# Rework of the seven-product FFN gate/up stage: operand sums kept in fixed scratch tiles, products reordered, PSUM accumulation flags set per matmul

A Trainium2 kernel in Tile, reviewed for correctness before it was run.

## The reference

~~~python
import jax, jax.numpy as jnp
from jax import lax
import numpy as np
D_MODEL = 1024
BATCH = 1
SEQ = 128
DEPTH = 1
DEC_BATCH = 1
DEC_SEQ = 2048
PAST_LEN = 128
GRID_W = 64
N_DN_HEADS = 4
DN_HEAD_K = 128
DN_HEAD_V = 128
QK_WIDTH = N_DN_HEADS * DN_HEAD_K
DN_WIDTH = N_DN_HEADS * DN_HEAD_V
N_FOURIER_GROUPS = 4
FOURIER_GROUP = 128
FOURIER_WIDTH = N_FOURIER_GROUPS * FOURIER_GROUP
MIX_WIDTH = DN_WIDTH + FOURIER_WIDTH
N_DIR = 2
CONV_K = 3
CHUNK = 64
D_FF = -(-8 * D_MODEL // (3 * 256)) * 256
QKV_WIDTH = 2 * QK_WIDTH + DN_WIDTH
IN_SPLITS = [QKV_WIDTH, QKV_WIDTH + DN_WIDTH, QKV_WIDTH + DN_WIDTH + N_DIR * N_DN_HEADS,
             QKV_WIDTH + DN_WIDTH + 2 * N_DIR * N_DN_HEADS]
IN_COLS = QKV_WIDTH + DN_WIDTH + 2 * N_DIR * N_DN_HEADS + FOURIER_WIDTH
RMS_EPS = 1e-6
kernel_name = "hybrid_deltanet_fourier_diffusion_step"
def rmsnorm(x, g):
    xf = x.astype(jnp.float32)
    y = xf * lax.rsqrt(jnp.mean(xf * xf, axis=-1, keepdims=True) + RMS_EPS)
    return (y * g.astype(jnp.float32)).astype(x.dtype)
def l2norm(x):
    return x * lax.rsqrt(jnp.sum(x * x, axis=-1, keepdims=True) + 1e-6)
def short_conv(x, w):
    C = x.shape[-1]
    return lax.conv_general_dilated(x, w[:, None, :].astype(x.dtype), window_strides=(1,),
                                    padding=[(CONV_K // 2, CONV_K // 2)],
                                    dimension_numbers=('NWC', 'WIO', 'NWC'),
                                    feature_group_count=C)
def to_chunks(t):
    B, N = t.shape[:2]
    t = t.reshape(B, N // CHUNK, CHUNK, *t.shape[2:])
    return jnp.moveaxis(t, 2, 3)
def gated_delta_chunked(q, k, v, beta, log_a, s0):
    B, N, H, _ = q.shape
    DV = v.shape[-1]
    q, k, v, beta, log_a = map(to_chunks, (q, k, v, beta, log_a))
    g = jnp.cumsum(log_a, axis=-1)
    idx = jnp.arange(CHUNK)
    incl = idx[:, None] >= idx[None, :]
    strict = idx[:, None] > idx[None, :]
    decay = jnp.exp(jnp.where(incl, g[..., :, None] - g[..., None, :], -jnp.inf))
    kk = jnp.einsum('bnhik,bnhjk->bnhij', k, k)
    a_mat = jnp.where(strict, beta[..., :, None] * decay * kk, 0.0)
    eye = jnp.eye(CHUNK, dtype=q.dtype)
    rhs = jnp.concatenate([beta[..., None] * v, (beta * jnp.exp(g))[..., None] * k], axis=-1)
    sol = lax.linalg.triangular_solve(eye + a_mat, rhs, left_side=True, lower=True,
                                      unit_diagonal=True)
    u_v, w = sol[..., :DV], sol[..., DV:]
    aqk = jnp.einsum('bnhik,bnhjk->bnhij', q, k) * decay
    qg = q * jnp.exp(g)[..., None]
    g_last = g[..., -1:]
    kd = k * jnp.exp(g_last - g)[..., None]
    gl = jnp.exp(g_last[..., 0])
    xs = tuple(jnp.moveaxis(t, 1, 0) for t in (u_v, w, qg, aqk, kd, gl))
    def step(s, inp):
        u_v_c, w_c, qg_c, aqk_c, kd_c, gl_c = inp
        u = u_v_c - jnp.einsum('bhck,bhkv->bhcv', w_c, s)
        o = jnp.einsum('bhck,bhkv->bhcv', qg_c, s) + jnp.einsum('bhij,bhjv->bhiv', aqk_c, u)
        s = gl_c[..., None, None] * s + jnp.einsum('bhck,bhcv->bhkv', kd_c, u)
        return s, o
    s_end, o = lax.scan(step, s0, xs)
    o = jnp.moveaxis(jnp.moveaxis(o, 0, 1), 3, 2).reshape(B, N, H, DV)
    return o, s_end
def bidir_delta(q, k, v, beta, log_a, s0_f, s0_b):
    o_f, s_f = gated_delta_chunked(q, k, v, beta[:, :, 0], log_a[:, :, 0], s0_f)
    flip = lambda t: jnp.flip(t, axis=1)
    o_b, s_b = gated_delta_chunked(flip(q), flip(k), flip(v), flip(beta[:, :, 1]),
                                   flip(log_a[:, :, 1]), s0_b)
    return o_f + flip(o_b), s_f, s_b
def fourier_mix(f, w_fno, on_grid):
    B, N, _ = f.shape
    ff = f.astype(jnp.float32).reshape(B, N, N_FOURIER_GROUPS, FOURIER_GROUP)
    if on_grid:
        rows = N // GRID_W
        ff = ff.reshape(B, rows, GRID_W, N_FOURIER_GROUPS, FOURIER_GROUP)
        spec = jnp.fft.fftn(ff, axes=(1, 2, 4)).real
    else:
        spec = jnp.fft.fftn(ff, axes=(1, 3)).real
    spec = spec.reshape(B, N, N_FOURIER_GROUPS, FOURIER_GROUP) * (N * FOURIER_GROUP) ** -0.5
    out = jnp.einsum('bngc,gcd->bngd', spec, w_fno.astype(jnp.float32))
    return out.reshape(B, N, FOURIER_WIDTH).astype(f.dtype)
def trunk_layer(x, cond, s0_f, s0_b, on_grid, w_ada, b_ada, g_mix, w_in, w_conv, a_log,
                dt_bias, g_o, w_fno, w_out, g_ffn, w_gu, w_down):
    B, N, _ = x.shape
    mod = (jax.nn.silu(cond) @ w_ada + b_ada)[..., None, :]
    shift1, scale1, gate1, shift2, scale2, gate2 = jnp.split(mod, 6, axis=-1)
    h = rmsnorm(x, g_mix) * (1 + scale1) + shift1
    p = h @ w_in
    qkv, z, a_raw, b_raw, f = jnp.split(p, IN_SPLITS, axis=-1)
    qkv = jax.nn.silu(short_conv(qkv, w_conv)).astype(jnp.float32)
    q, k, v = jnp.split(qkv, [QK_WIDTH, 2 * QK_WIDTH], axis=-1)
    q = l2norm(q.reshape(B, N, N_DN_HEADS, DN_HEAD_K)) * DN_HEAD_K ** -0.5
    k = l2norm(k.reshape(B, N, N_DN_HEADS, DN_HEAD_K))
    v = v.reshape(B, N, N_DN_HEADS, DN_HEAD_V)
    beta = jax.nn.sigmoid(b_raw.astype(jnp.float32)).reshape(B, N, N_DIR, N_DN_HEADS)
    log_a = -jnp.exp(a_log.astype(jnp.float32)) * jax.nn.softplus(
        a_raw.astype(jnp.float32).reshape(B, N, N_DIR, N_DN_HEADS) + dt_bias.astype(jnp.float32))
    o, s_f, s_b = bidir_delta(q, k, v, beta, log_a, s0_f, s0_b)
    o = rmsnorm(o, g_o) * jax.nn.silu(z.astype(jnp.float32).reshape(B, N, N_DN_HEADS, DN_HEAD_V))
    mix = jnp.concatenate([o.reshape(B, N, DN_WIDTH).astype(x.dtype),
                           fourier_mix(f, w_fno, on_grid)], axis=-1)
    x = x + gate1 * (mix @ w_out)
    h2 = rmsnorm(x, g_ffn) * (1 + scale2) + shift2
    gt, up = jnp.split(h2 @ w_gu, 2, axis=-1)
    x = x + gate2 * ((jax.nn.silu(gt) * up) @ w_down)
    return x, s_f, s_b
def setup_inputs(seed: int = 0) -> dict:
    key = jax.random.key(seed)
    ks = jax.random.split(key, 24)
    nrm = lambda k, s, sc: jax.random.normal(k, s, jnp.float32) * sc
    L, D, H = DEPTH, D_MODEL, N_DN_HEADS
    state_shape = (DEC_BATCH, L, H, DN_HEAD_K, DN_HEAD_V)
    dt = jnp.exp(jax.random.uniform(ks[13], (L, N_DIR, H), jnp.float32,
                                    np.log(1e-3), np.log(1e-1)))
    return {
        "x_prompt": nrm(ks[0], (BATCH, SEQ, D), 1.0),
        "x_sample": nrm(ks[1], (DEC_BATCH, DEC_SEQ, D), 1.0),
        "c": nrm(ks[2], (DEC_BATCH, D), 1.0),
        "state_dn_fwd": nrm(ks[3], state_shape, DN_HEAD_K ** -0.5),
        "state_dn_bwd": nrm(ks[4], state_shape, DN_HEAD_K ** -0.5),
        "c_ctx": nrm(ks[5], (D,), 1.0),
        "w_ada": nrm(ks[6], (L, D, 6 * D), D ** -0.5),
        "b_ada": nrm(ks[7], (L, 6 * D), 0.02),
        "g_mix": 1.0 + nrm(ks[8], (L, D), 0.02),
        "w_in": nrm(ks[9], (L, D, IN_COLS), D ** -0.5),
        "w_conv": nrm(ks[10], (L, CONV_K, QKV_WIDTH), CONV_K ** -0.5),
        "a_log": jnp.log(jax.random.uniform(ks[11], (L, N_DIR, H), jnp.float32, 1.0, 16.0)),
        "dt_bias": dt + jnp.log(-jnp.expm1(-dt)),
        "g_o": 1.0 + nrm(ks[12], (L, DN_HEAD_V), 0.02),
        "w_fno": nrm(ks[14], (L, N_FOURIER_GROUPS, FOURIER_GROUP, FOURIER_GROUP), FOURIER_GROUP ** -0.5),
        "w_out": nrm(ks[15], (L, MIX_WIDTH, D), MIX_WIDTH ** -0.5),
        "g_ffn": 1.0 + nrm(ks[16], (L, D), 0.02),
        "w_gu": nrm(ks[17], (L, D, 2 * D_FF), D ** -0.5),
        "w_down": nrm(ks[18], (L, D_FF, D), D_FF ** -0.5),
        "g_final": 1.0 + nrm(ks[19], (D,), 0.02),
    }
def reference(x_prompt, x_sample, c, state_dn_fwd, state_dn_bwd, c_ctx, w_ada, b_ada, g_mix,
              w_in, w_conv, a_log, dt_bias, g_o, w_fno, w_out, g_ffn, w_gu, w_down, g_final):
    bp = x_prompt.shape[0]
    zero = jnp.zeros((bp, N_DN_HEADS, DN_HEAD_K, DN_HEAD_V), jnp.float32)
    hp, hs = x_prompt, x_sample
    new_f, new_b = [], []
    for l in range(DEPTH):
        w = (w_ada[l], b_ada[l], g_mix[l], w_in[l], w_conv[l], a_log[l], dt_bias[l], g_o[l],
             w_fno[l], w_out[l], g_ffn[l], w_gu[l], w_down[l])
        hp, s_f, s_b = trunk_layer(hp, c_ctx, zero, zero, False, *w)
        new_f.append(s_f)
        new_b.append(s_b)
        hs, _, _ = trunk_layer(hs, c, state_dn_fwd[:, l].astype(jnp.float32),
                               state_dn_bwd[:, l].astype(jnp.float32), True, *w)
    y_prompt = rmsnorm(hp, g_final)
    y_sample = rmsnorm(hs, g_final)
    new_state_fwd = jnp.stack(new_f, axis=1)
    new_state_bwd = jnp.stack(new_b, axis=1)
    return (y_prompt, y_sample, new_state_fwd, new_state_bwd)
_drawn_inputs = setup_inputs
def setup_inputs(seed=0):
    import zlib
    import numpy as np
    out = dict(_drawn_inputs(seed))
    spreads = {}
    factors = {'state_dn_fwd': 5.427, 'state_dn_bwd': 5.266, 'g_o': 8.0, 'g_ffn': 4.241, 'g_final': 2.797}
    for name, (base, spread) in spreads.items():
        noise = np.random.default_rng([zlib.crc32(name.encode()), seed]).standard_normal(out[name].shape)
        drawn = base * np.exp(spread * noise) if base else spread * noise
        out[name] = __import__('jax').numpy.asarray(drawn.astype(out[name].dtype))
    for name, factor in factors.items():
        out[name] = (out[name] * factor).astype(out[name].dtype)
    return out
~~~

## The kernel before

This version deadlocked:

~~~text
DeadlockException: Deadlock detected!
Tile x_f_17899 (needed by I-18483, InstDMACopy from kernel.py::1181) is waiting for a slot of tag 'h21h' of pool 'ffn_h' (bufs=1); all of that tag's slots are held by h2_14683.
Tile gf_17900 (needed by I-17901, InstDMACopy from kernel.py::1139) is waiting for a slot of tag 'h21l' of pool 'ffn_h' (bufs=1); all of that tag's slots are held by h2_14684.
Tile w_gu_14937 (needed by I-14938, InstDMACopy from kernel.py::1065) is waiting for a slot of tag 'st' of pool 'stage_d' (bufs=3); all of that tag's slots are held by w_gu_14794, w_gu_14796, w_gu_14935.
Tile S_14842 (needed by I-14843, InstTensorTensor from kernel.py::103) is waiting for a slot of tag 'S' (without tag= or offset=, a tile's tag is its name) of pool 'ffn_t' (bufs=2); all of that tag's slots are held by S_14821, S_14823.
If the tiles on a line above must be live at the same time, raise bufs= for their tag or give some of them another tag.
  line 1234, in kernel: with tile.TileContext(nc, schedule_with_timeline_sim=True) as tc:
~~~

Parts that the change does not touch are left out, as marked.

~~~python
from collections import deque
from contextlib import ExitStack, contextmanager
from functools import partial
from itertools import chain
import numpy as np
import concourse.bass as bass
import concourse.tile as tile
from concourse import mybir
F32 = mybir.dt.float32
F32R = mybir.dt.float32r
I32 = mybir.dt.int32
AF = mybir.ActivationFunctionType
ALU = mybir.AluOpType
PSUM = bass.MemoryType.PSUM
DRAM = bass.MemoryType.DRAM
P = 128
D = 1024
KT = D // P
NS = 2048
NP = 128
N = NS + NP
NT = N // P
CH = 64
NC = N // CH
H = 4
DFF = 2816
FT = DFF // P
EPS = 1e-6
FW = 528
BLK = 256
BW = BLK + 2
ORDER = [0, 7, 1, 6, 2, 5, 3, 4]
BLOCKS = [[16, 8, 7, 9, 6, 10], [5, 11, 4, 12, 3, 13], [2, 14, 1, 15, 0]]
FFN_AT = {t: n * P for n, t in enumerate(sum(BLOCKS, []))}
M = 6 * P
HM = M // 2
CONSTS = {}
def _consts():
    parts = {"all": [], "gates": [], "fourier": []}
    def put(group, name, m):
        CONSTS[name] = (group, sum(x.shape[1] for x in parts[group]), m.shape[1])
        parts[group].append(np.asarray(m, np.float64).astype(np.float32))
# ... lines 43 to 58 left out
    put("all", "mask_f", np.tile(np.where(c[None, :] >= c[:, None], 0.0, -1e30), (2, 1)))
    put("all", "mask_b", np.tile(np.where(c[None, :] <= c[:, None], 0.0, -1e30), (2, 1)))
# ... lines 61 to 66 left out
    put("fourier", "row_c", np.kron(np.cos(a32), np.eye(4)) * s)
    put("fourier", "row_ns", -np.kron(np.sin(a32), np.eye(4)) * s)
    put("fourier", "row_32", np.tile(np.concatenate([np.cos(a32), -np.sin(a32)], 1) * s, (4, 1)))
    a128 = 2 * np.pi * ((i[:, None] * i[None, :]) % P) / P
    put("fourier", "dft", np.concatenate([np.cos(a128), np.sin(a128)], 1))
    put("fourier", "ndft_s", -np.sin(a128))
    return {k: np.concatenate(v, 1) for k, v in parts.items()}
CONST_ARRAYS = _consts()
LANE_ID = np.tile(np.eye(CH, dtype=np.float32).reshape(1, 8, 1, 8, CH), (2, 1, 8, 1, 1)).reshape(P, 8, CH)
class K:
# ... lines 77 to 79 left out
    def fill(self, us):
        while us > 0 and self.pending:
            try:
                us -= next(self.pending[0])
# ... lines 84 to 88 left out
    def c(self, name):
        group, at, w = CONSTS[name]
        return self.cst[group][:, at:at + w]
    def load_consts(self, pool, group):
        t = pool.tile([P, CONST_ARRAYS[group].shape[1]], F32, name="const_" + group, bufs=1)
        self.nc.sync.dma_start(t, self.A["const_" + group])
        self.cst[group] = t
    def pool(self, ctx, name, bufs=1, side=None, **kw):
        return ctx.enter_context(self.tc.tile_pool(name=name, bufs=bufs, side=side, reuse_waits="tile", **kw))
    def mm(self, out, lhsT, rhs, start=True, stop=True):
        self.nc.tensor.matmul(out, lhsT=lhsT, rhs=rhs, start=start, stop=stop)
    def tr(self, out, in_):
        self.nc.tensor.transpose(out=out, in_=in_, identity=self.c("ident")[:in_.shape[0], :in_.shape[0]])
    def tt(self, out, a, b, op, eng=None):
        (eng or self.nc.vector).tensor_tensor(out=out, in0=a, in1=b, op=op)
    def ts(self, out, a, s1, op0, s2=None, op1=None, eng=None):
        kw = {} if op1 is None else {"op1": op1}
        (eng or self.nc.vector).tensor_scalar(out=out, in0=a, scalar1=s1, scalar2=s2, op0=op0, **kw)
    def stt(self, out, a, s, b, op0, op1):
        self.nc.vector.scalar_tensor_tensor(out=out, in0=a, scalar=s, in1=b, op0=op0, op1=op1)
    def act(self, out, in_, f=AF.Copy, **kw):
        self.nc.scalar.activation(out=out, in_=in_, func=f, **kw)
    def bank(self, tag):
        return self.ps.tile([P, 512], F32, tag=tag, name=tag, bufs=self.banks[tag])
    def split(self, hi, lo, src, eng=None, copy=None):
        if copy:
            copy.tensor_copy(hi, src)
        else:
            self.act(hi, src)
        self.tt(lo, src, hi.bitcast(F32), ALU.subtract, eng=eng)
    def rsqrt(self, out, x):
        nh = self.neg_half
# ... lines 121 to 123 left out
    def rstd(self, x, junk):
        ss = self.small.tile([P, 1], F32, tag="ss", name="ss", bufs=4)
        self.act(junk, x, AF.Square, accum_out=ss)
        self.ts(ss, ss, 1.0 / D, ALU.mult, EPS, ALU.add, eng=self.nc.gpsimd)
        r = self.small.tile([P, 1], F32, tag="rstd", name="rstd", bufs=4)
        self.rsqrt(r, ss)
        return r
    def build(self):
        tc = self.tc
        with ExitStack() as ctx:
            self.const = self.pool(ctx, "const", side="left")
            self.small = self.pool(ctx, "small", 2, side="left")
            self.dram = ctx.enter_context(tc.tile_pool(name="dram", bufs=1, space=DRAM))
# ... lines 137 to 141 left out
    def psum(self, *banks):
        self.banks = dict(zip(("m", "acc", "tr"), banks))
        with self.tc.tile_pool(name="ps", bufs=2, space=PSUM, reuse_waits="tile") as self.ps:
            yield
    def setup(self):
        nc, A, const = self.nc, self.A, self.const
        self.cst = {}
        cond = const.tile([P, KT, 2], F32, name="cond")
        nc.sync.dma_start(cond, A["condT"])
        cs = const.tile([P, KT, 2], F32, name="cs")
        self.act(cs, cond, AF.Silu)
        self.cs4 = const.tile([P, KT, 4], F32R, name="cs4")
        self.cs2 = const.tile([P, KT, 4], F32R, name="cs2")
# ... lines 155 to 158 left out
        self.neg_half = const.tile([P, 1], F32, name="neg_half")
        nc.gpsimd.memset(self.neg_half, -0.5)
        self.b_ada = const.tile([P, 48], F32, name="b_ada")
        nc.sync.dma_start(self.b_ada, A["b_adaT"])
        self.gains = const.tile([P, 2, KT], F32, name="gains")
        nc.sync.dma_start(self.gains, A["gainsT"])
        self.mod_cols = const.tile([P, 2, 2, KT, 2], F32, name="mod_cols")
        self.g_o = const.tile([P, 1], F32, name="g_o")
        nc.sync.dma_start(self.g_o, A["g_o"])
        self.wconv = const.tile([P, 12, 3], F32, name="wconv")
# ... lines 169 to 186 left out
    def mod_part(self, part, tiles, bank, *engs):
        nc, A = self.nc, self.A
        v = self.small.tile([P, KT, 4], F32, tag="modv", name="modv", bufs=1)
        for a in range(0, D, 512):
# ... lines 191 to 202 left out
            row = self.stage.tile([4, 512], F32, tag="st", name="row")
# ... lines 204 to 209 left out
        self.tt(v[:, :, 0:2], v[:, :, 0:2], v[:, :, 2:4], ALU.add)
        return v[:, :, 0:2], bias
    def ada_tiles(self):
        while True:
            raw = self.stage.tile([P, 2, 512], F32, tag="st", name="w_raw")
            for _ in range(2):
                w = self.stage.tile([P, 2, 512], F32R, tag="ada", name="w_ada", bufs=2)
# ... lines 217 to 224 left out
    def load_split(self, hi, lo, src, width, raw_p, tag, *engs):
        raw = raw_p.tile([P, width], F32, tag=tag, name="w_raw")
        self.nc.sync.dma_start(raw, src)
        self.split(hi[:, :width], lo[:, :width], raw, *engs)
    def norm(self, x, which, work):
        h = work.tile([P, KT, P], F32, tag="h", name="h")
        rstd = self.rstd(x, h.rearrange("p k t -> p (k t)"))
        xn = work.tile([P, D], F32, tag="sq", name="xn")
        for g in range(2):
            sl = slice(g * 512, (g + 1) * 512)
            self.act(xn[:, sl], x[:, sl], AF.Copy, scale=rstd)
        return xn, h
    def norm_T(self, xn, h, which, r, hi, lo):
        for g in range(2):
# ... lines 239 to 242 left out
            for j in range(4):
# ... lines 244 to 247 left out
                else:
                    self.act(h[:, k], ps[:, j * P:(j + 1) * P], AF.Identity, scale=a, bias=b)
            if hi is not None:
                ks = slice(g * 4, g * 4 + 4)
                self.split(hi[:, ks], lo[:, ks], h[:, ks])
# ... lines 253 to 260 left out
    def phase_ab(self):
        nc, A = self.nc, self.A
        with ExitStack() as left:
# ... lines 264 to 270 left out
            self.sets = [inv.tile([P, 2, 2, 4, 4, 2], F32, name=f"set{i}") for i in range(2)]
            self.setp = inv.tile([P, 2, 2, 2, 2], F32, name="setp")
# ... lines 273 to 279 left out
    def w_half(self, half):
        return [[self.wp.tile([P, 512], F32R, tag=f"w{half}{i}{k}", name="w_in") for k in range(KT)] for i in "hl"]
    def load_halves(self, w, col, *engs):
        for k in range(0, KT, 2):
            raw = self.stage.tile([P, 2, 512], F32, tag="st", name="w_raw")
# ... lines 285 to 289 left out
    def phase_a(self, wk):
        nc, A = self.nc, self.A
        self.ab = self.stage.tile([P, NT, 16], F32, name="ab", bufs=1)
        with ExitStack() as ctx:
            wp = self.pool(ctx, "wf", side="right")
            work = self.pool(ctx, "work_a", 2, side="right")
            def tiles():
                while True:
                    for hi, lo in zip(*self.w_half(0)):
                        yield hi, lo, self.hb.tile([P, 1, 512], F32, tag="hb", name="w_raw")
            qk = self.load_halves(wk, 512)
            for i, _ in enumerate(self.mod_columns(0, tiles(), "m")):
                if i % 8 == 4:
                    next(qk)
            wq = self.w_half(0)
            wh = [wp.tile([P, FW], F32R, name=f"wfh{k}") for k in range(KT)]
            wl = [wp.tile([P, FW], F32R, name=f"wfl{k}") for k in range(KT)]
            for k in range(KT):
                self.load_split(wh[k], wl[k], A["w_in"][k * P:(k + 1) * P, 2048:2048 + FW], FW, self.stage, "st")
            rest = self.ada_tiles(), "m", nc.gpsimd
            self.mod = chain(self.mod_columns(1, *rest), self.mod_gate(0, *rest), self.mod_gate(1, *rest))
            qk = chain(qk, self.load_halves(wq, 0))
            for n, t in enumerate([16] + list(range(16))):
                rows = slice(t * P, (t + 1) * P)
                x = work.tile([P, D], F32, tag="x", name="x")
                nc.sync.dma_start(x, A["x"][rows])
                hi = work.tile([P, KT, P], F32R, tag="hi", name="hi")
                lo = work.tile([P, KT, P], F32R, tag="lo", name="lo")
# ... lines 318 to 320 left out
                f = work.tile([P, 512], F32, tag="f", name="f")
                for a, b in ((0, 264), (264, FW)):
                    ps = self.bank("acc")
                    for k in range(KT):
                        self.mm(ps[:, :b - a], hi[:, k], wh[k][:, a:b], start=(k == 0), stop=False)
                        self.mm(ps[:, :b - a], hi[:, k], wl[k][:, a:b], start=False, stop=False)
                        self.mm(ps[:, :b - a], lo[:, k], wh[k][:, a:b], start=False, stop=(k == KT - 1))
                    if a == 0:
                        nc.vector.tensor_copy(self.ab[:, t], ps[:, :16])
# ... lines 330 to 334 left out
                if n == 8:
                    ahead = self.load_h(0)
        return wq, ahead
    def gates(self):
        nc, A, const = self.nc, self.A, self.const
        W = [P, 2, 2, NC]
        self.beta = self.stage.tile(W, F32, name="beta", bufs=1)
        self.g = self.stage.tile(W, F32, name="g", bufs=1)
        self.eg = const.tile(W, F32, name="eg")
        self.egs = const.tile(W, F32, name="egs")
        self.ed = const.tile(W, F32, name="ed")
        self.gl = const.tile([P, 2, 2, 2, NC], F32, name="gl")
        self.nsr = const.tile(W, F32, name="nsr")
        self.qs = const.tile([P, 2, NC], F32, name="qs")
        with ExitStack() as ctx:
            wk = self.pool(ctx, "work_g", side="right")
            self.load_consts(wk, "gates")
            t4 = lambda name: wk.tile([P, 4, NC], F32, name=name)
            gsc = wk.tile([P, 4, 2, NT, 2], F32, name="gsc")
            dtb = wk.tile([P, 4], F32, name="dtb")
            ea = wk.tile([P, 4], F32, name="ea")
# ... lines 356 to 371 left out
            ab = wk.tile([P, 2, 4, NC], F32, name="ab_abs")
# ... lines 373 to 396 left out
            ps, ps2 = self.bank("m"), self.bank("m")
            for d, n in enumerate("fb"):
                lad = lall[:, d * half:(d + 1) * half]
                self.mm(ps[:, d * half:(d + 1) * half], self.c(f"tri_{n}"), lad)
# ... lines 401 to 408 left out
            gr = wk.tile([half, 2, P], F32, name="gr")
# ... lines 410 to 418 left out
            dl = wk.tile([P, full], F32, name="dl")
            self.tt(dl, ps[:, 2 * full:3 * full], g, ALU.subtract)
            self.act(f1(self.ed), dl, AF.Exp)
    def load_h(self, n):
# ... lines 423 to 431 left out
        for k in range(KT):
            if n == 0:
                pair = []
                for l in range(2):
                    t = self.hb.tile([P, BW + NP], F32R, tag="hb", name="hb")
# ... lines 437 to 441 left out
            t = self.hb.tile([P, 2, BW], F32R, tag="hb", name="hb")
            nc.sync.dma_start(t.bitcast(F32), self.hT[:, :, k, start:start + BW].rearrange("l p t -> p l t"))
            tiles.append((t[:, 0], t[:, 1]))
        return tiles, segs, width
    def project(self, tiles, width, w, col):
        ps = self.bank("acc")
        o = ps[:, :width]
        for k in range(KT):
            hi, lo = tiles[k][0][:, :width], tiles[k][1][:, :width]
            wh, wl = (x[k][:, col:col + P] for x in w)
            self.mm(o, wh, hi, start=(k == 0), stop=False)
            self.mm(o, wh, lo, start=False, stop=False)
            self.mm(o, wl, hi, start=False, stop=(k == KT - 1))
        return ps
    def conv_silu(self, pool, ps, segs, n, silu):
        w = self.wconv
        width = segs[-1][0] + segs[-1][1] + segs[-1][3]
        raw = pool.tile([P, BW + NP], F32, tag="conv", name="conv_in")
        ys = [pool.tile([P, BLK], F32, tag="y", name="y", bufs=3) for _ in segs]
# ... lines 461 to 469 left out
    def qk_pass(self, work, wq, wk, ahead):
        nc, sets, setp = self.nc, self.sets, self.setp
        late = deque()
        for n, b in enumerate(ORDER):
# ... lines 474 to 480 left out
            def outs(q, slot):
                kqs[q].extend(work.tile([P, 4, 4, CH], F32, tag="kq", name="kq", bufs=3)
                              for _ in groups[len(kqs[q]):])
                return [t[:, :g[1], slot] for g, t in zip(groups, kqs[q])]
            order = [(q, h2, which) for q in range(2) for h2 in range(2) for which in (1, 0)]
            if n == 7:
                order.sort(key=lambda x: -x[2])
            left = [4, 4]
            for i, (q, h2, which) in enumerate(order):
# ... lines 490 to 492 left out
                if dTs is None:
                    dTs = [self.decays(work, *g[:2]) for g in groups]
                    ssks = [work.tile([P, 2, 4], F32, tag="ssk", name="ssk", bufs=3) for _ in groups]
# ... lines 496 to 514 left out
        while late:
            late.popleft()()
        return ahead
    def decays(self, work, c0, m):
        nc = self.nc
        dT = work.tile([P, 2, 4, 2, CH], F32, tag="dT", name="dT")
# ... lines 521 to 523 left out
        for q in range(2):
            w = [P, m, 2, CH]
            self.tt(dT[:, q, :m], dT[:, q, :m],
                    self.g[:, :, q, c0:c0 + m].rearrange("p d c -> p c d").unsqueeze(3).to_broadcast(w), ALU.subtract)
            self.tt(dT[:, q, :m], dT[:, q, :m], mask.unsqueeze(1).to_broadcast(w), ALU.add)
        if m < 4:
            for q in range(2):
                self.act(dT[:, q, :m], dT[:, q, :m], AF.Exp)
        else:
            self.act(dT, dT, AF.Exp)
        return dT
    def pair_products(self, work, n, c0, m, kq, dT, q, ssk):
        nc = self.nc
        kc = work.tile([P, 4, 2, CH], F32, tag="kc", name="kc", bufs=1)
        self.act(kc[:, :m], kq[:, :m, ::3])
        sq = work.tile([P, 4, 4, CH], F32, tag="sq", name="sq", bufs=1)
# ... lines 540 to 546 left out
        la = work.tile([P, 2, 4, 2, CH], F32, tag="la", name="la", bufs=1)
# ... lines 548 to 558 left out
        kt = work.tile([P, 4, P], F32, tag="kt", name="kt", bufs=1)
# ... lines 560 to 568 left out
    def scales(self, work, c0, m, st, ssk):
        nc = self.nc
        k1 = work.tile([P, 2, 4], F32, tag="k1", name="k1")
        self.ts(k1[:, :, :m], ssk[:, :, :m], 1e-6, ALU.add)
        rk = work.tile([P, 2, 4], F32, tag="rk", name="rk")
        self.rsqrt(rk[:, :, :m], k1[:, :, :m])
        r2 = work.tile([P, 2, 4], F32, tag="r2", name="r2")
        nc.vector.reciprocal(out=r2[:, :, :m], in_=k1[:, :, :m])
        cs = slice(c0, c0 + m)
        for d in range(2):
            s0, s1 = (st[:, i, d].rearrange("p c q -> p q c") for i in range(2))
            self.tt(s0, self.beta[:, d, :, cs], r2[:, :, :m], ALU.mult)
            self.tt(s1, self.beta[:, d, :, cs], rk[:, :, :m], ALU.mult)
            self.stt(self.nsr[:, d, :, cs], self.eg[:, d, :, cs], -1.0, rk[:, :, :m], ALU.mult, ALU.mult)
    def rows_of(self, pool, cols, dst):
# ... lines 584 to 586 left out
        r = pool.tile([P, P], F32, tag="rows", name="rows")
        self.nc.vector.tensor_copy(r[:m], ps[:m, :P])
        self.nc.sync.dma_start(dst, r[:m])
    def inv_input(self, raw, sc):
        pool = self.inv
        lt = pool.tile([P, CH, CH], F32, tag="inv_b", name="inv_b")
# ... lines 593 to 595 left out
        for a in range(0, CH, 16):
            r = slice(a, a + 16)
            self.tt(lt[b, r], raw[b, :, r].rearrange("p a b -> p b a"), sc[b, 0, r].unsqueeze(2).to_broadcast(w), ALU.mult)
            self.tt(lt[f, r], raw[f, r], sc[f, 0].unsqueeze(1).to_broadcast(w), ALU.mult)
        return lt
    def invert(self, s):
        nc, pool, st = self.nc, self.inv, self.sets[s]
        self.rows_of(pool, st.rearrange("p s d n c q -> p (s d n c q)"), self.srow_d[s].rearrange("s u x -> (s u) x"))
        sc = pool.tile([P, 2, CH], F32, tag="inv_s", name="inv_s")
        nc.sync.dma_start(sc, self.srow_d[s].rearrange("s u (h i) -> (u h) s i", h=2))
        raw = pool.tile([P, CH, CH], F32, tag="inv_a", name="inv_a")
# ... lines 607 to 611 left out
        tmp = pool.tile([P, 1024], F32, tag="inv_m", name="inv_m")
# ... lines 613 to 620 left out
        out = pool.tile([P, CH, CH], F32, tag="inv_a", name="inv_o")
# ... lines 622 to 630 left out
    def invert_prompt(self):
# ... lines 632 to 634 left out
        sc = pool.tile([P, 2, CH], F32, tag="inv_s", name="inv_s")
        tb = pool.tile([P, 8], F32, tag="inv_tb", name="inv_tb")
        raw = pool.tile([P, CH, CH], F32, tag="inv_a", name="inv_a")
        tp = self.tp_d.rearrange("d c q h j i -> d (c q h) j i")
        for d in range(2):
            for g in range(8):
# ... lines 641 to 648 left out
        tmp = pool.tile([P, 1024], F32, tag="inv_m", name="inv_m")
# ... lines 650 to 659 left out
        out = pool.tile([P, 8 * CH], F32, tag="inv_b", name="inv_o")
# ... lines 661 to 663 left out
        for g in range(8):
            ls = slice(g * 8, g * 8 + 8)
            nc.sync.dma_start(tp[0, :, g * 8:(g + 1) * 8], out[ls].rearrange("p (a b) -> p a b", a=8))
            ls = slice(CH + g * 8, CH + g * 8 + 8)
            nc.sync.dma_start(tp[1, :, :, g * 8:(g + 1) * 8], out[ls].rearrange("p (a b) -> p a b", b=8))
        yield 1.0
    def v_pass(self, work, wv, wz, ahead):
        nc, A = self.nc, self.A
        late = deque()
        for n in [7] + list(range(7)):
# ... lines 674 to 677 left out
            groups = [(b * 4, 4, work.tile([P, 4, H, CH], F32, tag="vt", name="vt"))]
            if n == 0:
                groups.append((32, 2, work.tile([P, 2, H, CH], F32, tag="vtp", name="vtp", bufs=1)))
# ... lines 681 to 691 left out
            for t, off in toks:
                ps = self.bank("acc")
                for k in range(KT):
                    hi, lo = (x[:, off:off + P] for x in tiles[k])
                    wh, wl = wz[0][k], wz[1][k]
                    self.mm(ps, hi, wh, start=(k == 0), stop=False)
                    self.mm(ps, hi, wl, start=False, stop=False)
                    self.mm(ps, lo, wh, start=False, stop=(k == KT - 1))
                z = work.tile([P, 512], F32, tag="z", name="z")
                self.act(z, ps, AF.Silu)
# ... lines 702 to 709 left out
    def v_rows(self, work, c0, m, vt):
        nc = self.nc
        vs = work.tile([P, 4, 2, P], F32, tag="vs", name="vs")
# ... lines 713 to 719 left out
    def beside(self, us):
        while us > 0 and self.others:
            try:
                cost = next(self.others[0])
# ... lines 724 to 729 left out
    def scan1(self):
# ... lines 731 to 737 left out
        self.e2 = oacc.tile([P, 2, NC], F32, name="e2")
        self.ts(self.e2, self.qs, P * EPS, ALU.mult, P * EPS * 1e-6, ALU.add)
        self.bd = {}
        for d in range(2):
            for kind, count, m in (("a", 3, 2), ("t", 2, 4), ("r", 2, 2)):
                for n in range(count):
                    t = self.bd[d, kind, n] = oacc.tile([P, m, P], F32, name=f"bd{d}{kind}{n}")
                    nc.gpsimd.memset(t, 0.0)
        self.states = {}
        for d in range(2):
            for h in range(H):
                st = self.states[d, h] = sp.tile([P, P], F32, tag=f"S{d}{h}", name="S")
                nc.gpsimd.memset(st, 0.0)
        self.steps([(s, 32 + s, 33 - s) for s in range(2)], (0.9, 0.9, 0.9))
        for d in range(2):
            for h in range(H):
                nc.sync.dma_start(A["s_out"][d, h], self.states[d, h])
                st = self.states[d, h] = sp.tile([P, P], F32, tag=f"S{d}{h}", name="S")
# ... lines 756 to 773 left out
    def steps(self, steps, us):
        for slot, *cs in steps:
            heads = [h for d, c in enumerate(cs) for h in self.chunk_step(d, c, slot)]
            for stage in range(3):
                for h in heads:
# ... lines 779 to 781 left out
    def chunk_step(self, d, c, slot):
        nc, sp = self.nc, self.sc_p
        pk = sp.tile([P, 1024], F32, tag=f"pk{d}", name="pk")
# ... lines 785 to 797 left out
        kt = pk[:, 768:].rearrange("p (q k) -> p q k", q=2)
        first = c not in self.o_tiles
        if first:
            self.o_tiles[c] = self.oacc.tile([P, 2, P], F32, tag="o", name="o", bufs=34)
        o = self.o_tiles[c]
        lo, hi = slice(0, CH), slice(CH, P)
        def pair(q):
            s0, s1 = self.states[d, 2 * q], self.states[d, 2 * q + 1]
            ps = self.bank("m")
            b0, b1, bu, bo = (ps[:, i * P:(i + 1) * P] for i in range(4))
            self.mm(b0, kq[:, q, 0], s0)
            self.mm(b1, kq[:, q, 1], s1)
            r = sp.tile([P, P], F32, tag=f"r{d}{q}", name="r", bufs=1)
            sc = self.nsr[:, d, q, c:c + 1]
# ... lines 812 to 814 left out
            part = o[:, q] if first else sp.tile([P, P], F32, tag=f"o{d}{q}", name="o_part")
# ... lines 816 to 819 left out
            u = sp.tile([P, P], F32, tag=f"u{d}{q}", name="u", bufs=1)
# ... lines 821 to 827 left out
            for h2, (st, src) in enumerate(((s0, b0), (s1, b1))):
                new = sp.tile([P, P], F32, tag=f"S{d}{2 * q + h2}", name="S")
                self.stt(new, st, self.gl[:, h2, d, q, c:c + 1], src, ALU.mult, ALU.add)
                self.states[d, 2 * q + h2] = new
            self.tt(o[:, q], o[:, q], bo, ALU.add)
            if not first:
                self.tt(o[:, q], o[:, q], part, ALU.add, eng=nc.gpsimd)
        return [pair(q) for q in range(2)]
    def mod_gate(self, which, tiles, *source):
        v, bias = yield from self.mod_part(3 * which + 2, tiles, *source)
        gate = self.small.tile([P, 2, KT], F32, tag="gate", name="gate", bufs=1)
# ... lines 839 to 841 left out
        rows = self.stage.tile([2 * KT, P], F32, tag="st", name="gate_rows")
        self.act(rows, pt[:2 * KT, :P])
        self.nc.scalar.dma_start(self.gate_d[which].rearrange("r (k p) -> (r k) p", p=P), rows)
    def fourier(self, g, fc, sums):
        nc, A = self.nc, self.A
        gs = slice(g * P, (g + 1) * P)
        w = fc.tile([P, P], F32, tag="w", name="w_fno")
        nc.sync.dma_start(w, A["w_fno"][g])
        f = fc.tile([P, NT, P], F32, tag="f", name="f_g")
# ... lines 851 to 854 left out
        mixf = fp.tile([P, N], F32, tag="mixf", name="mixf")
# ... lines 856 to 859 left out
        cw = fp.tile([P, 4, P], F32, tag="cw", name="cw")
# ... lines 861 to 866 left out
        ab = fp.tile([P, 2, P], F32, tag="abp", name="abp")
        self.act(ab.rearrange("p s t -> p (s t)"), pp[:, 0:2 * P], AF.Copy, scale=(NP * P) ** -0.5)
        rc = fp.tile([P, 16, P], F32, tag="rc", name="rc")
# ... lines 870 to 882 left out
        for h in range(2):
# ... lines 884 to 896 left out
            x, y = (fp.tile([P, 4, 32, 4], F32, tag=f"xy{i}", name="xy") for i in range(2))
# ... lines 898 to 902 left out
            for k in range(4):
                m, at = 4 - int(h == k == 0), 52 - 16 * h - k
                self.tt(grid[:, :, at:at + 4 * m - 3:4], x[:, :m, :, k].rearrange("p s r -> p r s"),
                        y[:, :m, :, k].rearrange("p s r -> p r s"), ALU.subtract)
            if h == 0:
                nc.vector.tensor_copy(grid[:, :, 0], x[:, 3, :, 0])
# ... lines 909 to 921 left out
    def channels(self, fp, cols, w):
# ... lines 923 to 925 left out
        uv = fp.tile([P, 256], F32, tag="uv", name="uv", bufs=2)
        self.act(uv[:m], pu[:m, 0:256])
        return uv
    def load_wout(self, wo, raw):
        nc, A = self.nc, self.A
        self.woh = [wo.tile([P, D], F32R, name=f"woh{k}") for k in range(KT)]
        self.wol = [wo.tile([P, D], F32R, name=f"wol{k}") for k in range(KT)]
        for k in range(KT):
            w = raw.tile([P, D], F32, tag="wst", name="w_raw")
            nc.sync.dma_start(w, A["w_out"][k * P:(k + 1) * P])
            if k < H:
                self.act(self.woh[k], w, AF.Copy, scale=self.g_o)
                self.stt(self.wol[k], w, self.g_o, self.woh[k].bitcast(F32), ALU.mult, ALU.subtract)
            else:
                self.split(self.woh[k], self.wol[k], w)
        self.g1 = lambda r: self.gate1(wo, r)
    def gate1(self, wo, r):
        g = wo.tile([P, D], F32, tag="g1", name="g1")
        (self.nc.sync if r else self.nc.gpsimd).dma_start(g, self.gate_d[0, r].partition_broadcast(P))
        return g
    def outputs(self):
        g1, tail, ahead = self.g1(1), None, None
        while True:
            while not self.ready:
                yield None
            t = self.ready.popleft()
# ... lines 952 to 960 left out
            tmp = self.wk.tile([P, D], F32, tag="sq", name="gx")
            for i in range(2):
                sl = slice(i * 512, (i + 1) * 512)
                ps = self.bank("acc")
                for k in range(KT):
# ... lines 966 to 969 left out
                    yield 0.64
                    if i == 0 and k == 6 and tail:
                        tail()
                        tail = None
                        yield 1.7
                    if i == 1 and k == 0 and self.ready and self.ready[0] is not None:
                        ahead = self.mixed(self.ready[0])
                    if i == 1 and k == 5 and ahead:
                        ahead = ahead()
                        yield 0.9
                self.tt(tmp[:, sl], ps, g1[:, sl], ALU.mult)
                self.tt(x[:, sl], x[:, sl], tmp[:, sl], ALU.add)
            if t == 16:
                g1 = self.g1(0)
            rows = slice(t * P, (t + 1) * P)
            self.nc.scalar.dma_start(self.x1_d[rows], x)
# ... lines 986 to 991 left out
    def mixed(self, t):
        nc, A, wk = self.nc, self.A, self.wk
        rows = slice(t * P, (t + 1) * P)
        mh = wk.tile([P, KT, P], F32R, tag="mh", name="mh")
        ml = wk.tile([P, KT, P], F32R, tag="ml", name="ml")
        mf = wk.tile([P, 4, P], F32, tag="mf", name="mf", bufs=1)
        nc.sync.dma_start(mf, self.mixf_d[:, :, rows].rearrange("g p t -> p g t"))
        self.split(mh[:, 4:], ml[:, 4:], mf)
        x = wk.tile([P, D], F32, tag="x", name="x_c")
        nc.sync.dma_start(x, A["x"][rows])
        os = []
        for c2 in range(2):
            c = 2 * t + c2
            o = self.o_tiles.pop(c)
            z = wk.tile([P, 2, P], F32, tag="z", name="z_s")
            nc.sync.dma_start(z, self.z_d[:, c * CH:(c + 1) * CH].rearrange("h i q v -> h i (q v)"))
            ss = self.small.tile([P, 2], F32, tag="sso", name="sso")
            junk = wk.tile([P, P], F32, tag="junk", name="junk", bufs=1)
# ... lines 1010 to 1012 left out
            rw = self.small.tile([P, 2], F32, tag="rwo", name="rwo")
# ... lines 1014 to 1017 left out
        def make():
            pt = self.bank("tr")
            for c2, o in enumerate(os):
                for q in range(2):
                    self.tr(pt[:, q * 256 + c2 * P:q * 256 + (c2 + 1) * P], o[:, q])
# ... lines 1023 to 1025 left out
            for h in range(2):
                self.act(dh[:, :, 1 - h], pv[:, :, h])
                self.tt(dl[:, :, 1 - h], pv[:, :, h], dh[:, :, 1 - h].bitcast(F32), ALU.subtract)
            return mh, ml, x
        return make
    def ffn_inputs(self, off, sub):
        nc = self.nc
        names = ("h11", "T2", "T3", "T1", "h21", "h22", "T4")
        out = {n: [self.hp.tile([P, 4, HM], F32R, tag=n + x, name="h2") for x in "hl"] for n in names}
        for c in range(4):
            r = []
            for k in (c, c + 4):
                t = self.st.tile([P, D], F32, tag="st", name="h2_raw")
                nc.sync.dma_start(t[:, :2 * sub], self.h2_d[:, k, off:off + 2 * sub])
                r.append(t)
            h11, h12 = r[0][:, :sub], r[0][:, sub:2 * sub]
            h21, h22 = r[1][:, :sub], r[1][:, sub:2 * sub]
            def put(name, src):
                hi, lo = out[name]
                self.split(hi[:, c, :sub], lo[:, c, :sub], src)
            def total(name, a, b):
                t = self.tp.tile([P, 512], F32, tag="S", name="T")
                self.tt(t[:, :sub], a, b, ALU.subtract)
                put(name, t[:, :sub])
                return t[:, :sub]
            put("h11", h11)
            t1 = total("T1", h12, h11)
            t2 = total("T2", h22, t1)
            total("T3", h22, h12)
            total("T4", h21, t2)
            put("h21", h21)
            put("h22", h22)
        return out
    def gate_up(self, j, h2, a, sub, tag):
        nc, A = self.nc, self.A
        raws = []
        for part in range(2):
            col = part * DFF + j * P
            raw = self.st.tile([P, KT, P], F32, tag="st", name="w_gu")
            nc.sync.dma_start(raw, A["w_gu"][:, col:col + P].rearrange("(k p) c -> p k c", p=P))
            flat = raw.rearrange("p k c -> p (k c)")
            raws.extend((flat[:, :512], flat[:, 512:]))
        g1, g2, u1, u2 = raws
        def total(x, y, op):
            t = self.tp.tile([P, 512], F32, tag="S", name="S")
            self.tt(t, x, y, op)
            return t
        def product(ps, w, name, start=True):
            wh = self.wp.tile([P, 512], F32R, tag="wh", name="wh")
            wl = self.wp.tile([P, 512], F32R, tag="wl", name="wl")
            self.split(wh, wl, w)
            hh, hl = h2[name]
            o = ps[:, :sub]
            for k in range(4):
                ws = slice(k * P, (k + 1) * P)
                self.mm(o, wh[:, ws], hh[:, k, :sub], start=start and k == 0, stop=False)
                self.mm(o, wh[:, ws], hl[:, k, :sub], start=False, stop=False)
                self.mm(o, wl[:, ws], hh[:, k, :sub], start=False, stop=k == 3)
            return o
        x, y, z, q = (self.bank(tag) for _ in range(4))
        v, u = (self.tp.tile([P, HM], F32, tag=n, name=n)[:, :sub] for n in "VU")
        a1, a2 = a[:, :sub], a[:, sub:2 * sub]
        o = product(x, g1, "h11")
        self.act(v, o)
        s1 = total(u2, u1, ALU.add)
        s2 = total(s1, g1, ALU.subtract)
        o = product(y, s2, "T2")
        self.tt(v, v, o, ALU.add)
        o = product(z, total(g1, u1, ALU.subtract), "T3")
        self.tt(u, v, o, ALU.add)
        o = product(q, s1, "T1")
        self.tt(u, u, o, ALU.add)
        o = product(x, g2, "h21", start=False)
        self.act(a1, o, AF.Silu)
        o = product(q, total(g2, s2, ALU.subtract), "h22", start=False)
        self.tt(a2, v, o, ALU.add)
        self.act(a2, a2, AF.Silu)
        o = product(z, u2, "T4", start=False)
        self.tt(v, v, o, ALU.add)
        self.tt(a2, a2, u, ALU.mult)
        self.tt(a1, a1, v, ALU.mult)
    def phase_d(self):
        nc, A = self.nc, self.A
        with ExitStack() as ctx:
            st = self.st = self.pool(ctx, "stage_d", 3, side="left")
            wp = self.wp = self.pool(ctx, "ffn_w", 6, side="left")
            self.hp = self.pool(ctx, "ffn_h", side="left")
            self.tp = self.pool(ctx, "ffn_t", 2, side="left")
            up = self.pool(ctx, "ffn_a", side="left")
            off = 0
            for blk in BLOCKS:
                m = len(blk) * P
                sub = m // 2
                end = blk is BLOCKS[-1]
                h2 = self.ffn_inputs(off, sub)
                off += m
                acts = []
                for j in range(FT):
                    a = up.tile([P, M], F32, tag="a", name="a", bufs=FT)
                    self.gate_up(j, h2, a, sub, "m" if j % 2 else "acc")
                    acts.append(a)
                def room(name, dtype, *parts):
                    out = []
                    for x in parts:
                        t = self.hp.tile([P, 4, HM], dtype, tag=x, name=name).rearrange("p k t -> p (k t)")
                        w = M if name in ("ah", "al") else 512
                        out.extend(t[:, i * w:(i + 1) * w] for i in range(4 * HM // w))
                    return out
                ahs, als = room("ah", F32R, "h22h"), room("al", F32R, "h22l")
                tmps = room("gy", F32, "T4h", "T4l")
                xs_ = room("x_f", F32, "h21h")
                gs = self.hp.tile([P, 4, HM], F32, tag="h21l", name="gf").rearrange("p k t -> p (k t)")
                gf, g2 = gs[:, :D], gs[:, D:]
                nc.sync.dma_start(gf, A["g_final"].partition_broadcast(P))
                if end:
                    ehs, els = room("ah", F32R, "T1h", "T3h"), room("al", F32R, "T1l", "T3l")
                ss = self.small.tile([P, 2, 6], F32, tag="ssf", name="ssf", bufs=1)
                nx = 0
                for half in range(2):
                    cols = slice(half * 512, (half + 1) * 512)
                    pss = [self.bank("acc" if n % 2 else "m") for n in range(len(blk))]
                    last = 4 if half and end else 0
                    ends = []
                    for k in range(FT):
                        i = k - FT + last
                        ah, al = (ehs[i], els[i]) if i >= 0 else (ahs[k % 2], als[k % 2])
                        wh = wp.tile([P, 512], F32R, tag="wh", name="dh")
                        wl = wp.tile([P, 512], F32R, tag="wl", name="dl")
                        self.split(ah[:, :m], al[:, :m], acts[k][:, :m])
                        raw = st.tile([P, D], F32, tag="st", name="w_dn")
                        nc.sync.dma_start(raw[:, :512], A["w_down"][k * P:(k + 1) * P, cols])
                        self.split(wh, wl, raw[:, :512])
                        if i >= 0:
                            ends.append((ah, al, wh, wl))
                            continue
                        for n in range(len(blk)):
                            self.down(pss[n], n, ah, al, wh, wl, k)
                    g2r = None
                    for n, t in enumerate(blk):
                        for i, parts in enumerate(ends):
                            self.down(pss[n], n, *parts, FT - last + i)
                        r = int(t == 16)
                        if r != g2r:
                            g2r = r
                            nc.sync.dma_start(g2, self.gate_d[1, r, cols].partition_broadcast(P))
                        rows = slice(t * P, (t + 1) * P)
                        tmp = tmps[n]
                        self.tt(tmp, pss[n], g2, ALU.mult)
                        xs = []
                        for h in range(half + 1):
                            if last:
                                x = up.tile([P, M], F32, tag="a", name="x_f", bufs=FT)[:, :512]
# ... lines 1178 to 1188 left out
                        rstd = self.small.tile([P, 1], F32, tag="rstd", name="rstd", bufs=4)
# ... lines 1190 to 1195 left out
                        for h in range(2):
                            eng.dma_start(A["y"][rows, h * 512:(h + 1) * 512], xs[h])
    def down(self, ps, n, ah, al, wh, wl, k):
        ts = slice(n * P, (n + 1) * P)
        self.mm(ps, ah[:, ts], wh, start=(k == 0), stop=False)
        self.mm(ps, ah[:, ts], wl, start=False, stop=False)
        self.mm(ps, al[:, ts], wh, start=False, stop=(k == FT - 1))
OUTS = {"y": (N, D), "s_out": (2, H, P, P)}
def host_arrays(i):
    f = lambda a: np.ascontiguousarray(a)
    a = {k: np.asarray(v) for k, v in i.items()}
    return {
        "x": f(np.concatenate([a["x_sample"][0], a["x_prompt"][0]], 0)),
        "condT": f(np.stack([a["c"][0], a["c_ctx"]], 0).reshape(2, KT, P).transpose(2, 1, 0)),
# ... lines 1210 to 1226 left out
def kernel(**inputs):
# ... lines 1228 to 1231 left out
    A = {k: nc.dram_tensor(k, v.shape, mybir.dt.from_np(v.dtype), kind="ExternalInput").ap() for k, v in arrays.items()}
    A |= {k: nc.dram_tensor(k, s, F32, kind="ExternalOutput").ap() for k, s in OUTS.items()}
# ... lines 1234 to 1236 left out
    y, s = got["y"], got["s_out"]
    return (y[None, NS:], y[None, :NS], s[None, None, 0], s[None, None, 1])
~~~

## The change

The FFN gate and up projections are computed as a 2×2 block product with seven multiplications instead of eight, each one an fp32r hi/lo product of three matmul terms. The change keeps the chain of weight sums in one scratch tile `S`, updated in place, with the separate difference in `S3`. It moves the `T1` product ahead of the update that overwrites its operand, so no third live scratch tile is needed. Second products that continue in a bank already read are marked with `skip_group_check`.

~~~diff
--- before.py
+++ after.py
@@ -1029,9 +1029,9 @@
             return mh, ml, x
         return make
     def ffn_inputs(self, off, sub):
         nc = self.nc
-        names = ("h11", "T2", "T3", "T1", "h21", "h22", "T4")
+        names = ("h11", "T1", "T2", "T3", "h21", "h22", "T4")
         out = {n: [self.hp.tile([P, 4, HM], F32R, tag=n + x, name="h2") for x in "hl"] for n in names}
         for c in range(4):
             r = []
             for k in (c, c + 4):
@@ -1042,18 +1042,17 @@
             h21, h22 = r[1][:, :sub], r[1][:, sub:2 * sub]
             def put(name, src):
                 hi, lo = out[name]
                 self.split(hi[:, c, :sub], lo[:, c, :sub], src)
-            def total(name, a, b):
-                t = self.tp.tile([P, 512], F32, tag="S", name="T")
-                self.tt(t[:, :sub], a, b, ALU.subtract)
-                put(name, t[:, :sub])
-                return t[:, :sub]
+            def total(name, t, a, b):
+                self.tt(t, a, b, ALU.subtract)
+                put(name, t)
+            s, s3 = (self.tp.tile([P, 512], F32, tag=n, name=n)[:, :sub] for n in ("S", "S3"))
             put("h11", h11)
-            t1 = total("T1", h12, h11)
-            t2 = total("T2", h22, t1)
-            total("T3", h22, h12)
-            total("T4", h21, t2)
+            total("T1", s, h12, h11)
+            total("T2", s, h22, s)
+            total("T3", s3, h22, h12)
+            total("T4", s, h21, s)
             put("h21", h21)
             put("h22", h22)
         return out
     def gate_up(self, j, h2, a, sub, tag):
@@ -1065,40 +1064,39 @@
             nc.sync.dma_start(raw, A["w_gu"][:, col:col + P].rearrange("(k p) c -> p k c", p=P))
             flat = raw.rearrange("p k c -> p (k c)")
             raws.extend((flat[:, :512], flat[:, 512:]))
         g1, g2, u1, u2 = raws
-        def total(x, y, op):
-            t = self.tp.tile([P, 512], F32, tag="S", name="S")
-            self.tt(t, x, y, op)
-            return t
         def product(ps, w, name, start=True):
             wh = self.wp.tile([P, 512], F32R, tag="wh", name="wh")
             wl = self.wp.tile([P, 512], F32R, tag="wl", name="wl")
             self.split(wh, wl, w)
             hh, hl = h2[name]
             o = ps[:, :sub]
             for k in range(4):
                 ws = slice(k * P, (k + 1) * P)
-                self.mm(o, wh[:, ws], hh[:, k, :sub], start=start and k == 0, stop=False)
-                self.mm(o, wh[:, ws], hl[:, k, :sub], start=False, stop=False)
-                self.mm(o, wl[:, ws], hh[:, k, :sub], start=False, stop=k == 3)
+                for i, (w_, h_) in enumerate(((wh, hh), (wh, hl), (wl, hh))):
+                    nc.tensor.matmul(o, lhsT=w_[:, ws], rhs=h_[:, k, :sub], start=start and k == i == 0,
+                                     stop=k == 3 and i == 2, skip_group_check=not start)
             return o
         x, y, z, q = (self.bank(tag) for _ in range(4))
         v, u = (self.tp.tile([P, HM], F32, tag=n, name=n)[:, :sub] for n in "VU")
         a1, a2 = a[:, :sub], a[:, sub:2 * sub]
+        s, s3 = (self.tp.tile([P, 512], F32, tag=n, name=n) for n in ("S", "S3"))
         o = product(x, g1, "h11")
         self.act(v, o)
-        s1 = total(u2, u1, ALU.add)
-        s2 = total(s1, g1, ALU.subtract)
-        o = product(y, s2, "T2")
+        self.tt(s, u2, u1, ALU.add)
+        oq = product(q, s, "T1")
+        self.tt(s, s, g1, ALU.subtract)
+        o = product(y, s, "T2")
         self.tt(v, v, o, ALU.add)
-        o = product(z, total(g1, u1, ALU.subtract), "T3")
+        self.tt(s3, g1, u1, ALU.subtract)
+        o = product(z, s3, "T3")
         self.tt(u, v, o, ALU.add)
-        o = product(q, s1, "T1")
-        self.tt(u, u, o, ALU.add)
+        self.tt(u, u, oq, ALU.add)
         o = product(x, g2, "h21", start=False)
         self.act(a1, o, AF.Silu)
-        o = product(q, total(g2, s2, ALU.subtract), "h22", start=False)
+        self.tt(s, g2, s, ALU.subtract)
+        o = product(q, s, "h22", start=False)
         self.tt(a2, v, o, ALU.add)
         self.act(a2, a2, AF.Silu)
         o = product(z, u2, "T4", start=False)
         self.tt(v, v, o, ALU.add)
~~~

## The check

The check is the build for the chip, then a run in the instruction-level simulator with its race detector on. The run must end, and the outputs must be finite and agree with the reference within bounds. The ways it can end:

A. it passes
B. a data race: two accesses to the same memory (SBUF, PSUM or DRAM) that nothing orders, a PSUM bank conflict among them
C. a semaphore race: a wait that different increments can meet, or an increment or clear that is not ordered with a wait and can change what the wait sees
D. deadlock or hang: instructions wait on each other for ever, whether the build finds the cycle, the simulator stops, or the run times out
E. NaN or inf turns up in an output or on the way
F. wrong values: finite, but they differ from the reference by more than the check allows
G. a read of memory that was never written or still holds another tile's data, or an access out of bounds
H. the build refuses the kernel: no space, an operand or instruction that the hardware rules do not allow, or a check of the builder such as low-precision accumulation
I. the chip stops the program with an error

## The review, before the run

**The old cycle.** With `S` at two slots, s1 and s2 were both live when `g1 - u1` wanted a third slot. s1 could only be released by the split for `product(q, s1, "T1")`. That split's `wh` tile is first written after the `wh` of the `T3` product, which needed the third `S`.

Now `oq = product(q, s, "T1")` comes directly after the add, and S2 and S4 overwrite `s`. Each trip takes one `S` and one `S3`, with two slots each. No `wh` split waits on a scratch slot that a later split must free. This cycle is gone.

**Other slots.**
- `st`, 3 slots: two tiles per trip, and the third lets the next trip start. No use of an `st` tile needs one of a later trip.
- `wh`/`wl`, 6 slots: the last block holds four pairs in `ends`, which fits.
- PSUM: a trip first writes x, q, y, z. The six `pss` tiles already need three banks per tag. With three, z takes y's bank after `self.tt(v, v, o, ALU.add)`; with four there is no wait.
- `ffn_h`: the next block's `h21`, `h22` and `T4` wait for the `room` tiles. All `w_dn` loads precede that block's `h2_raw` in tag order, so the `st` tiles held there block nothing older.
- `a`: half 1 splits all 22 acts before `x_f` reuses the tag; 10 tiles against 22 slots.

**In-place updates.** `self.tt(s, s, g1, ...)` and `self.tt(s, g2, s, ...)` write exactly the elements they read. The ScalarE copy and VectorE subtract inside `split` read `s` before each overwrite, and Tile orders that reuse. In `ffn_inputs`, T1, T2 and T4 each pass through `put` before `s` changes.

**Algebra.** S1=u1+u2, S2=S1−g1, S3=g1−u1, S4=g2−S2; T1=h12−h11, T2=h22−T1, T3=h22−h12, T4=h21−T2.
- Bank x ends at g1·h11+g2·h21, the first gate half.
- v becomes P1+P6. u becomes P1+P6+P7+P5, the second up half.
- q ends at P5+S4·h22, so `a2` is the second gate half.
- z ends at P7+u2·T4. T4 has the opposite sign to the usual form, so adding gives the first up half.

**PSUM bits.** The first product in x, q and z sets `start` only at `k == i == 0` and writes all `:sub` columns on 128 partitions. The Trainium skill's PSUM page says the stop flag and engine reads leave the written bits alone, so the `start=False` product adds. Each bank is read before its second product: x by `act(v, o)`, q by `self.tt(u, u, oq, ...)`, z by `self.tt(u, v, o, ...)`. `skip_group_check=not start` covers only continuations.

**Shapes and initialisation.** `sub` is 384 or 320, within one bank. `ffn_inputs` writes and reads `S` and `S3` only up to `:sub`; `gate_up` writes all 512 columns. Down reads `[:, :m]`, with m = 2·sub.

**Numerics.** Three hi/lo terms remain per product; the extra additions are few and in fp32.

**Least trust: SBUF space.** `S3` adds 4 KiB per partition. stage_d 12, ffn_w 24, ffn_h 14×6=84, ffn_t 14 and ffn_a 66 make 200 KiB. The skill's SBUF page gives about 208 KiB usable, leaving 8 KiB for `const` and `small`. The visible const tiles come to about 4.6 KiB, the `all` constants at least 1 KiB, and `small` well under 1 KiB. That fits, with perhaps 1 to 2 KiB to spare, but some allocations are not shown. Second is a further slot cycle in the down stage, which the old build never reached; tracing found none.

Chances: A 64%, B 3%, C 2%, D 9%, E 1%, F 6%, G 3%, H 11%, I 1%.

Forecast: A

## The result

The version passed the check. It also gave the right result on a Trainium2 chip.

## Why

**What the earlier run shows.** The old report can be matched to trip j = 0 of one block by counting.
- After the `a` tile come two `w_gu` tiles with their loads (14794 to 14797), four banks, `V` and `U`, then the first product.
- Continuing the count puts `s1` at S_14821, `s2` at S_14823 and `total(g1, u1, ALU.subtract)` at S_14842.
- One trip is 141 numbers, and 22 trips from 14793 end at 17894. The fifth tile of the `room` calls is then 17899, the reported `x_f`.

In the old code order, `s1` and `s2` came first and took both `S` slots. The waiter, S_14842, came next. The last reads of `s1` and `s2` came after the waiter: `product(q, s1, "T1")` and `total(g2, s2, ALU.subtract)`.

The `T1` split could not run early. Its `wh` tile follows that of the `T3` product, and that split reads the tile still waiting for a slot. The `st` wait and the `h21h`/`h21l` waits lie behind this trip: its raw weights and the block's `h2` tiles still had readers to come.

**Why the new scratch works.** A trip now has two scratch tiles under two tags, `for n in ("S", "S3")`, each with two slots. `S` carries S1, S2 and S4 in turn, so no later sum of the trip needs another slot of `S` while an earlier one is live. The build and run ended, so no other slot cycle was met.

**Order around the in-place updates.** `oq = product(q, s, "T1")` stands before `self.tt(s, s, g1, ALU.subtract)`. Both reads in its `split` are therefore traced before the overwrite, and Tile orders the write after them. With the `T1` product left in its old place, bank q would have received S2·T1: finite wrong values (not run). `ffn_inputs` has the same shape: `total("T1", s, h12, h11)` splits `s` before `total("T2", s, h22, s)` replaces it.

**The partial sum in bank q.** The value P5 now stays in PSUM while the `T2` and `T3` products run in other banks. It is read by `self.tt(u, u, oq, ALU.add)`, which precedes `product(q, s, "h22", start=False)` in the code. Reversed, `u` would also have taken in S4·h22 (not run).

**Accumulation flags.** `start=start and k == i == 0` is true on one matmul of an opening product and on none of a continuing one. Each `bank` tile is `[P, 512]` F32, a whole bank, so the clearing matmul has no neighbour to harm. Bank x therefore keeps P1 when `product(x, g2, "h21", start=False)` adds to it. A second start there would have dropped g1·h11 (not run).

**Banks per trip.** First writes go x, q, y, z under one tag. The six `pss` tiles need three slots per tag. With three, z waits for y, which `self.tt(v, v, o, ALU.add)` frees without needing z.

**Space.** The review's sum of 200 KiB for phase D stands on the visible shapes, and the build accepted it.

**Not settled.** No run separates the edits. It is not shown whether the check would refuse the continuing products without `skip_group_check`, whether `S3` needed its own tag, how much SBUF is spare, or how close the outputs come to the bound. The reordered `names` changes no dataflow, since each name has its own tags.

## On a chip

The Trainium skill's page on PSUM says that the PSUM written-bits persist on the chip from one kernel to the next and are all set straight after `nrt_init`. By the code, the opening products in x, q and z clear them before `start=False` is used, and this version did give the right result on a Trainium2 chip. Nothing shown says how far its rounding there differs from the simulator's.

## The review in hindsight

The forecast was right. The deciding step was "That split's `wh` tile is first written after the `wh` of the `T3` product", followed by the check that the new order has no such wait. It explains the old cycle from the slot count and the tag order, and the tile numbers in the report bear it out.

One real gap is that the review names only the later reader of s1. `s2` was held as well, by `total(g2, s2, ALU.subtract)`, whose output was itself another `S` tile. Releasing s1 early would have let the waiting tile in, but the account of why both slots stayed full is incomplete without this reader of `s2`. The new code covers it through `self.tt(s, g2, s, ALU.subtract)`.

The space estimate was rightly marked as resting on allocations not shown.

## What to carry to other kernels

When scratch tiles share a tag, list each tile's last read or write, and for each later tile that finds every slot taken check that some holder's last read or write can run before that later tile is written. Check the order and the slots of the tag that this instruction itself writes into as well, because tiles of one tag are first written in code order. When the cure is an in-place update, check that every use of the old value stands before the overwrite. When a PSUM bank is read and then accumulated further, check that the read precedes the next matmul and that only the first matmul starts the group.
